# A change to a kernel

A Trainium2 kernel in Tile for eight cores. Each change is traced through the code before it is run; then its result is given, and at the end why.

## The inputs

From the reference program:

~~~python
D_MODEL = 1024
BATCH = 1
SEQ = 2048
DEPTH = 1
DELTA_HEAD_DIM = 128
DELTA_WIDTH = D_MODEL // 2
N_DELTA_HEADS = DELTA_WIDTH // DELTA_HEAD_DIM
SHORT_CONV = 5
CHUNK = 64
POOL_WINDOWS = (2, 4, 8, 16)
N_POOL_GROUPS = len(POOL_WINDOWS)
POOL_WIDTH = D_MODEL - DELTA_WIDTH
POOL_GROUP_DIM = POOL_WIDTH // N_POOL_GROUPS
MIX_WIDTH = DELTA_WIDTH + POOL_WIDTH
IN_COLS = 4 * DELTA_WIDTH + 4 * N_DELTA_HEADS + POOL_WIDTH
N_EXPERTS = 16
EC_CAPACITY = 2
EXPERT_FF = 2 * D_MODEL
RMS_EPS = 1e-6
kernel_name = 'hybrid_deltanet_pool_ecmoe_encoder'
_drawn_inputs = setup_float32
def setup_float32(seed: int = 0) -> dict:
    key = jax.random.key(0)
    ks = jax.random.split(key, 20)
    H = N_DELTA_HEADS
    nrm = lambda k, shape, fan_in: jax.random.normal(k, shape, jnp.float32) * (fan_in ** -0.5)
    gain = lambda k, shape: 1.0 + 0.02 * jax.random.normal(k, shape, jnp.float32)
    def dt_bias(k):
        dt = jnp.exp(jax.random.uniform(k, (DEPTH, H), jnp.float32, math.log(1e-3), math.log(1e-1)))
        return dt + jnp.log(-jnp.expm1(-dt))
    return {
        'x': jax.random.normal(ks[0], (BATCH, SEQ, D_MODEL), jnp.float32),
        'norm_mix_w': gain(ks[1], (DEPTH, D_MODEL)),
        'w_in': nrm(ks[2], (DEPTH, D_MODEL, IN_COLS), D_MODEL),
        'conv_w': nrm(ks[3], (DEPTH, SHORT_CONV, 3 * DELTA_WIDTH), SHORT_CONV),
        'a_log_fwd': jnp.log(jax.random.uniform(ks[4], (DEPTH, H), jnp.float32, 1.0, 16.0)),
        'dt_bias_fwd': dt_bias(ks[5]),
        'a_log_bwd': jnp.log(jax.random.uniform(ks[6], (DEPTH, H), jnp.float32, 1.0, 16.0)),
        'dt_bias_bwd': dt_bias(ks[7]),
        'head_norm_w': gain(ks[8], (DEPTH, DELTA_HEAD_DIM)),
        'pool_w': nrm(ks[9], (DEPTH, N_POOL_GROUPS, POOL_GROUP_DIM, POOL_GROUP_DIM), POOL_GROUP_DIM),
        'pool_scale': gain(ks[10], (DEPTH, POOL_WIDTH)),
        'w_out': nrm(ks[11], (DEPTH, MIX_WIDTH, D_MODEL), MIX_WIDTH),
        'norm_ffn_w': gain(ks[12], (DEPTH, D_MODEL)),
        'router_w': nrm(ks[13], (DEPTH, D_MODEL, N_EXPERTS), D_MODEL),
        'expert_w_gate': nrm(ks[14], (DEPTH, N_EXPERTS, D_MODEL, EXPERT_FF), D_MODEL),
        'expert_w_up': nrm(ks[15], (DEPTH, N_EXPERTS, D_MODEL, EXPERT_FF), D_MODEL),
        'expert_w_down': nrm(ks[16], (DEPTH, N_EXPERTS, EXPERT_FF, D_MODEL), EXPERT_FF),
        'norm_final_w': gain(ks[17], (D_MODEL,)),
    }
def setup_float32(seed=0):
    import zlib
    import numpy as np
    out = dict(_drawn_inputs(seed))
    spreads = {}
    factors = {'norm_mix_w': 3.033,
     'a_log_fwd': 3.184,
     'head_norm_w': 5.873,
     'pool_scale': 4.106,
     'norm_ffn_w': 4.433,
     'norm_final_w': 2.876}
    for name, (base, spread) in spreads.items():
        noise = np.random.default_rng([zlib.crc32(name.encode()), seed]).standard_normal(out[name].shape)
        drawn = base * np.exp(spread * noise) if base else spread * noise
        out[name] = __import__('jax').numpy.asarray(drawn.astype(out[name].dtype))
    for name, factor in factors.items():
        out[name] = (out[name] * factor).astype(out[name].dtype)
    return out
def setup_inputs():
    return {k: jnp.asarray(v).astype(jnp.bfloat16) for k, v in setup_float32(0).items()}
~~~

## The kernel

This version passes the check below. Parts that the changes do not touch are left out, as marked.

~~~python
import itertools
import numpy as np
from concourse import mybir, bass
from concourse.libnrt import PhysicalAddress, get_dma_mask_from_physical, logical_to_physical_core_id
BF = mybir.dt.bfloat16
F32 = mybir.dt.float32
H16 = mybir.dt.float16
U32 = mybir.dt.uint32
ALU = mybir.AluOpType
ACT = mybir.ActivationFunctionType
AX = mybir.AxisListType
C8 = ("core_a", "core_b", "hbm")
GROUPS = [list(range(8))]
EPS = 1e-6
OFFSET = 5
NSET = 3
STEPS = (2, -3, -8, -13, -18)
NWA, NWB = 4, 6
def input_shard_spec():
    w = (None, C8, None, None)
    return {"expert_w_gate": w, "expert_w_up": w, "expert_w_down": w}
def _consts():
    i = np.arange(128)
    row, col = i[:, None], i[None, :]
    lev = np.zeros((128, 7, 128), np.float32)
    for n, s in enumerate([1, 2, 4, 8, 16, 32, 64]):
        lev[:, n, :] = ((row // (2 * s)) == (col // (2 * s))) & ((row // s) % 2 == 1) & ((col // s) % 2 == 0)
    halo = np.ones((8, 16, 1), np.float32)
    halo[0, :8] = 0
    halo[7, 8:] = 0
    pw = np.zeros((3, 272, 4, 256), np.float32)
    for v, blk in enumerate((0, 1, 7)):
        for g, w in enumerate((2, 4, 8, 16)):
# ... lines 34 to 40 left out
    base = np.tile(256.0 * np.arange(8).reshape(8, 1, 1), (1, 128, 1))
    pos = np.zeros((128, 16, 2), np.float32)
    for c in range(16):
        pos[:, c, 0] = 2 * i + c % 2
        pos[:, c, 1] = c // 2
    rev = np.eye(128)[::-1]
    ij = np.concatenate([np.eye(128), rev], 1)
    misc = np.zeros((128, 256 + 128 + 32 + 896 + 256), np.float32)
    misc[:, 0:256] = np.arange(256)[None]
    misc[:, 256:384] = np.where(row < col, 0.0, -1.0)
    misc[:, 384:416] = pos.reshape(128, 32)
    misc[:, 416:1312] = lev.reshape(128, 896)
    misc[:, 1312:1568] = np.arange(256)[None] - 1000.0
    f = np.zeros((128, 4, 128), np.float32)
    f[:, 0] = rev
    f[:, 1] = row <= col
    f[:, 2] = np.where(col > row, 1e30, 0.0)
    sgn = np.tile(np.repeat([1.0, -1.0, 1.0, -1.0], 4)[None], (128, 1))
    f[:, 3, 0:16] = sgn
    return dict(ij=ij.astype(np.float16), cf=f.reshape(128, 512).astype(np.float32), halo=halo, base=base.astype(np.float32), pw=pw.astype(np.float16), misc=misc.astype(np.float16))
def kernel(tc, ins, outs):
    nc = tc.nc
    V, S, G, PE = nc.vector, nc.scalar, nc.gpsimd, nc.tensor
# ... lines 64 to 68 left out
    pw_d = nc.inline_tensor(cst["pw"], name="poolwin")
    misc_d = nc.inline_tensor(cst["misc"], name="miscc")
    hall_d = nc.dram_tensor("hall", [2048, 1024], H16)
    acc_d = nc.dram_tensor("acc", [2048, 1024], BF)
    pid = nc.partition_id()
    dirv = pid // 4
    with tc.sbuf_pool(name="sb", bufs=1) as sb, tc.psum_pool(name="ps", bufs=1) as ps:
        pool_u = tc.sbuf_pool(name="pu", bufs=1, side="right", reuse_waits="tile")
        su = pool_u.__enter__()
        pool_st = tc.sbuf_pool(name="pst", bufs=1, side="right", reuse_waits="tile")
        sst = pool_st.__enter__()
        pool_ab = tc.sbuf_pool(name="pab", bufs=1, reuse_waits="tile")
        sab = pool_ab.__enter__()
# ... lines 82 to 84 left out
        for lst, nm in ((Bz, "Bz"), (Zz, "Zz")):
            for j in range(NSET):
                lst.append(sst.tile([128, 6, 4, 128], H16, name=f"{nm}{j}"))
        S.preload_act_table_set("natural_log_exp_and_others")
        mh = sb.tile([128, 8], F32, name="mh")
        V.memset(mh[:], -0.5)
        epst = sb.tile([128, 1], F32, name="epst")
        V.memset(epst[:], EPS)
        def rsq(ap):
            G.tensor_tensor(out=ap, in0=ap, in1=mh[0:ap.shape[0], 0:ap.shape[1]], op=ALU.pow)
        def rsq_act(ap, n):
            S.activation(out=ap, in_=ap, func=ACT.Ln, scale=1.0 / n, bias=epst[0:ap.shape[0], :])
            S.activation(out=ap, in_=ap, func=ACT.Exp, scale=-0.5)
        def big(shape=(128, 512), dt=F32):
            return ps.tile(list(shape), dt, name="big", tag="big", bufs=5)
        x = ins["x"][0]
        xt = sb.tile([128, 2, 1024], BF, name="xt")
        xv = x[bass.ds(pid * 256, 256), :].rearrange("(i p) d -> p i d", p=128)
        xh = sa1.tile([16, 1024], BF, name="xh")
        ij = sb.tile([128, 256], H16, name="ij")
        ident, rev = ij[:, 0:128], ij[:, 128:256]
        vec = sb.tile([68, 128], BF, name="vec")
        hflag = sb.tile([16, 1], F32, name="hflag")
        nc.sync.dma_start(out=xt[:, 0, :], in_=xv[:, 0, :])
        nc.scalar.dma_start(out=ij[:], in_=ij_d[:, :])
        nc.sync.dma_start(out=xh[0:8, :], in_=x[bass.ds((pid * 256 + 2040) % 2048, 8), :])
        nc.sync.dma_start(out=xh[8:16, :], in_=x[bass.ds((pid * 256 + 256) % 2048, 8), :])
        nc.scalar.dma_start(out=vec[60:68, :], in_=ins["norm_mix_w"].rearrange("o (c p) -> (o c) p", p=128))
        nc.sync.dma_start(out=xt[:, 1, :], in_=xv[:, 1, :])
        nc.scalar.dma_start(out=vec[0:60, :], in_=ins["conv_w"][0].rearrange("s (c p) -> (s c) p", p=128))
        nc.scalar.dma_start(out=hflag[:], in_=halo_d[bass.ds(pid, 1), :, :].rearrange("o p f -> (o p) f"))
        alog = sa1.tile([128, 8], BF, name="alog")
        dtb = sa1.tile([128, 2, 2, 4], BF, name="dtb")
# ... lines 118 to 121 left out
        win = [(su if j >= 4 else sa1).tile([128, 8, n], BF, name=f"win{j}") for j, n in enumerate((512, 16, 512, 512, 512, 512))]
        wi = ins["w_in"][0].rearrange("(k p) c -> p k c", p=128)
        cols = (512, 2048, 1024, 0, 1536, 2064)
        for j, a in enumerate(cols):
            nc.sync.dma_start(out=win[j][:], in_=wi[:, :, a:a + win[j].shape[2]])
        wk, wab, wv, wq, wz, wu = win
        cf = sb.tile([128, 4, 128], F32, name="cf")
        G.dma_start(out=cf[:].rearrange("p a b -> p (a b)"), in_=cf_d[:, :])
        revf, trif = cf[:, 0, :], cf[:, 1, :]
        misc = sb.tile([128, 1568], H16, name="misc")
        G.dma_start(out=misc[:], in_=misc_d[:, :])
        iota, trm, pos, iom = misc[:, 0:256], misc[:, 256:384], misc[:, 384:416], misc[:, 1312:1568]
        lev = misc[:, 416:1312].rearrange("p (l s) -> p l s", l=7)
        base = sb.tile([128, 1], F32, name="base")
        G.dma_start(out=base[:], in_=base_d[bass.ds(pid, 1), :, :].rearrange("o p f -> (o p) f"))
        vec2 = sb.tile([13, 128], BF, name="vec2")
        G.dma_start(out=vec2[0:8, :], in_=ins["norm_ffn_w"].rearrange("o (c p) -> (o c) p", p=128))
        G.dma_start(out=vec2[8:9, :], in_=ins["head_norm_w"][:, :])
        G.dma_start(out=vec2[9:13, :], in_=ins["pool_scale"].rearrange("o (c p) -> (o c) p", p=128))
        rwt = sb.tile([128, 8, 16], BF, name="rwt")
        poolw = sb.tile([128, 4, 128], BF, name="poolw")
        pwin = su.tile([128, 3, 1024], H16, name="pwin")
        nc.sync.dma_start(out=poolw[:], in_=ins["pool_w"][0].rearrange("g c d -> c g d"))
        edge = (pid + 6) // 7 + pid // 7
        nc.sync.dma_start(out=pwin[:, 0:2, :], in_=pw_d[bass.ds(edge, 1), 0:256, :].rearrange("o (a p) f -> p (o a) f", p=128))
        nc.sync.dma_start(out=pwin[0:16, 2, :], in_=pw_d[bass.ds(edge, 1), 256:272, :].rearrange("o p f -> p (o f)"))
        nc.sync.dma_start(out=rwt[:], in_=ins["router_w"][0].rearrange("(k p) e -> p k e", p=128))
        ones_b = sb.tile([128, 128], H16, name="ones_b")
        V.memset(ones_b[:], 1.0)
        ones_f = sb.tile([128, 128], F32, name="ones_f")
        V.memset(ones_f[:], 1.0)
        ident_b = sb.tile([128, 128], BF, name="ident_b")
        maskb = sb.tile([128, 128], BF, name="maskb")
        G.tensor_copy(maskb[:], cf[:, 2, :])
        tri16 = sb.tile([128, 2, 128], H16, name="tri16")
        G.tensor_copy(tri16[:, 0], trif)
        G.tensor_scalar(out=tri16[:, 1], in0=trif, scalar1=-1.0, scalar2=None, op0=ALU.mult)
        def keep_warm(n):
            warm = big((128, 128))
            for j in range(n):
                PE.matmul(warm[:], lhsT=ones_b[:], rhs=ones_b[:], start=True, stop=True)
        E_ = mybir.EngineType
# ... lines 164 to 168 left out
        vecT = sb.tile([128, 68], F32, name="vecT")
        wmix = vecT[:, 60:68]
        diag = [(sa1 if w else sab).tile([128, 20, 128], H16, name=f"diag{w}") for w in range(3)]
        def diags(wch, eng):
            for h in range(4):
                for s in range(5):
                    j = 12 * s + 4 * wch + h
                    d = diag[wch][:, 4 * s + h, :]
                    e = eng[h]
                    if e is S:
                        S.mul(d, ident, vecT[:, j:j + 1])
                        continue
                    e.tensor_scalar(out=d, in0=ident, scalar1=vecT[:, j:j + 1], scalar2=None, op0=ALU.mult)
        junk = sb.tile([128, 1024], BF, name="junk")
        junk2 = sab.tile([128, 1024], BF, name="junk2")
        ss = sa1.tile([128, 4], F32, name="ss")
        V.memset(ss[:], 1.0)
        xn = sa1.tile([128, 2, 1024], H16, name="xn")
        xnh = sa1.tile([16, 1024], H16, name="xnh")
        xT = su.tile([128, 8, 272], H16, name="xT")
        S.activation(out=junk[:], in_=xt[:, 0, :], func=ACT.Square, accum_out=ss[:, 0:1])
        rsq_act(ss[:, 0:1], 1024)
        V.tensor_scalar(out=xn[:, 0, :], in0=xt[:, 0, :], scalar1=ss[:, 0:1], scalar2=None, op0=ALU.mult)
        V.scalar_tensor_tensor(out=junk2[:], in0=xt[:, 1, :], scalar=1.0, in1=xt[:, 1, :], op0=ALU.mult, op1=ALU.mult, accum_out=ss[:, 1:2])
# ... lines 193 to 197 left out
        S.activation(out=junk[0:16, :], in_=xh[:], func=ACT.Square, accum_out=ss[0:16, 2:3])
        rsq_act(ss[0:16, 2:3], 1024)
        xps = [big((128, 8, 128), H16) for i in range(3)]
        def norm_x(i):
            if i:
                V.tensor_scalar(out=xn[:, i, :], in0=xt[:, i, :], scalar1=ss[:, i:i + 1], scalar2=None, op0=ALU.mult)
            for k in range(8):
                PE.transpose(xps[i][:, k, :], xn[:, i, 128 * k:128 * k + 128], ident)
        def scale_x(i):
            V.tensor_tensor(out=xT[:, :, 8 + 128 * i:136 + 128 * i], in0=xps[i][:], in1=wmix.unsqueeze(2).broadcast_to([128, 8, 128]), op=ALU.mult)
# ... lines 208 to 211 left out
        V.tensor_tensor(out=ss[0:16, 2:3], in0=ss[0:16, 2:3], in1=hflag[:], op=ALU.mult)
# ... lines 213 to 219 left out
        V.tensor_tensor(out=xT[:, :, 0:8], in0=p[:, :, 0:8], in1=wmix.unsqueeze(2).broadcast_to([128, 8, 8]), op=ALU.mult)
        V.tensor_tensor(out=xT[:, :, 264:272], in0=p[:, :, 8:16], in1=wmix.unsqueeze(2).broadcast_to([128, 8, 8]), op=ALU.mult)
        keep_warm(6)
        Mg = sab.tile([128, 8, 2, 2], F32, name="Mg")
        nea = sa1.tile([128, 8], F32, name="nea")
        sp = sa1.tile([128, 3, 2, 16], F32, name="sp")
        gb = sa1.tile([128, 2, 2, 2, 4], F32, name="gb")
# ... lines 227 to 246 left out
        def gate_beta_rev():
            p = big((128, 2, 2, 4))
            PE.matmul(p[:], lhsT=revf, rhs=gb[:, :, 1], start=True, stop=True)
            for i in range(2):
                V.tensor_copy(Mg[:, 4:8, 1 - i].rearrange("p h w -> p w h"), p[:, i])
        Mk = sab.tile([128, 8, 2, 256], H16, name="Mk")
        Mq = sab.tile([128, 8, 2, 256], H16, name="Mq")
        pr = [(sa1 if w else sab).tile([128, 4, 260], H16, name=f"pr{w}") for w in range(3)]
        ssq = sab.tile([128, 2, 2, 4], F32, name="ssq")
        def proj(wch, w, hs):
            for h in hs:
                p = big((128, 260))
                for k in range(8):
                    PE.matmul(p[:], lhsT=w[:, k, 128 * h:128 * h + 128], rhs=xT[:, k, 6:266], start=(k == 0), stop=(k == 7))
                if h % 2:
                    S.copy(pr[wch][:, h, :], p[:])
                else:
                    V.tensor_copy(pr[wch][:, h, :], p[:])
        def conv(wch, i, out=None):
            p = big()
            for h in range(4):
                for s in range(5):
                    PE.matmul(p[:, 128 * h:128 * h + 128], lhsT=pr[wch][:, h, 128 * i + s:128 * i + s + 128], rhs=diag[wch][:, 4 * s + h, :], start=(s == 0), stop=(s == 4))
            if out is not None:
                S.activation(out=out, in_=p[:].rearrange("p (h d) -> p h d", h=4), func=ACT.Silu)
            return p
        def reverse(Mx, i, eng):
            p = big((128, 4, 128))
            PE.matmul(p[:], lhsT=rev, rhs=Mx[:, 0:4, i, 128:256], start=True, stop=True)
            if eng is S:
                S.copy(Mx[:, 4:8, 1 - i, 128:256], p[:])
            else:
                V.tensor_copy(Mx[:, 4:8, 1 - i, 128:256], p[:])
        sls = {}
        def conv_silu(wch, i):
            t = sab.tile([128, 4, 128], H16, name="sl", bufs=4)
            sls[wch, i] = t
            if wch:
                conv(wch, i, t[:])
                return
            p = conv(wch, i)
            th = sab.tile([128, 512], F32, name="th", bufs=2)
            S.activation(out=th[:], in_=p[:], func=ACT.Tanh, scale=0.5)
            V.scalar_tensor_tensor(out=t[:].rearrange("p h d -> p (h d)"), in0=th[:], scalar=1.0, in1=p[:], op0=ALU.add, op1=ALU.mult)
        def norms(wch):
            q = 1 if wch == 0 else 0
            for i in range(2):
                t = sls[wch, i]
                for h in range(4):
                    if q and h < 2:
                        S.activation(out=junk2[:, 128 * h:128 * h + 128], in_=t[:, h, :], func=ACT.Square, accum_out=ssq[:, q, i, h:h + 1])
                    else:
                        V.scalar_tensor_tensor(out=junk[:, 128 * h:128 * h + 128], in0=t[:, h, :], scalar=1.0, in1=t[:, h, :], op0=ALU.mult, op1=ALU.mult, accum_out=ssq[:, q, i, h:h + 1])
            sv = ssq[:, q].rearrange("p i h -> p (i h)")
            V.tensor_scalar(out=sv, in0=sv, scalar1=128.0 if q else 1.0, scalar2=512.0 * EPS if q else EPS, op0=ALU.mult, op1=ALU.add)
            rsq(sv)
        def scale_t(wch, Mx, tiles):
            q = 1 if wch == 0 else 0
            for i in tiles:
                if q:
                    qn = sab.tile([128, 4, 128], H16, name="qn", bufs=2)
                    dst = qn[:]
                else:
                    dst = Mx[:, 0:4, i, 128:256]
                for h in range(4):
                    if q and h > 1:
                        S.mul(dst[:, h, :], sls[wch, i][:, h, :], ssq[:, q, i, h:h + 1])
                    else:
                        V.tensor_scalar(out=dst[:, h, :], in0=sls[wch, i][:, h, :], scalar1=ssq[:, q, i, h:h + 1], scalar2=None, op0=ALU.mult)
                p, p2 = big((128, 4, 128)), big((128, 4, 128))
# ... lines 317 to 324 left out
        zs = sb.tile([128, 2, 512], H16, name="zs")
# ... lines 326 to 334 left out
        stk = sst.tile([128, 8, 512], H16, name="stk")
        stq = sst.tile([128, 8, 512], H16, name="stq")
        stg = sst.tile([128, 8, 4], F32, name="stg")
        def send(pairs):
            with tc.collective(replica_groups=GROUPS, shared_outs=[d[:] for d, _ in pairs], sems=len(pairs)) as cc:
                for (dst, src), sem in zip(pairs, cc.sems):
                    n = cc.remote_dma_broadcast_einops(dst[:], src[:].rearrange("p s i w -> p s (i w)"), remote_sem=sem, rearrange="R p S f -> S p R f")
                for (dst, src), sem in zip(pairs, cc.sems):
                    cc.wait_inc(sem, n, acquire=[dst[:]])
        send([(stg, Mg), (stk, Mk)])
        for j in range(1, NSET):
            for t in (Bz[j], Zz[j]):
                for h in range(2):
                    G.memset(t[:, 3 * h:3 * h + 3].rearrange("p l c s -> p (l c s)"), 0.0)
        slot_of = [dirv * (7 - 2 * b) + b if b < 4 else b - dirv * (2 * b - 7) for b in range(8)]
        for i in range(2):
            conv(2, i, Mq[:, 0:4, i, 128:256])
        S.preload_act_table_set("exp_and_others")
        proj(0, wq, range(2))
        G16 = sb.tile([128, 16, 2], F32, name="G16")
        for b in range(8):
            V.tensor_copy(G16[:, 2 * b:2 * b + 2, :].rearrange("p i w -> p (i w)"), stg[:].rearrange("p r f -> p (r f)")[:, bass.ds(slot_of[b] * 4, 4)])
        pg = ps.tile([128, 2, 16], F32, name="p4", tag="p4", bufs=2)
        PE.matmul(pg[:, 0, :], lhsT=trif, rhs=G16[:, :, 0], start=True, stop=True)
        PE.matmul(pg[:, 1, :], lhsT=ones_f[:], rhs=G16[:, :, 0], start=True, stop=True)
        ghl = sb.tile([128, 2, 16], H16, name="ghl")
        V.tensor_copy(ghl[:, 0, :], G16[:, :, 0])
        V.tensor_tensor(out=ghl[:, 1, :], in0=G16[:, :, 0], in1=ghl[:, 0, :], op=ALU.subtract)
        gg = sb.tile([128, 3, 16], F32, name="gg")
        V.tensor_copy(gg[:, 0, :], pg[:, 0, :])
        V.tensor_copy(gg[:, 2, :], pg[:, 1, :])
        V.tensor_tensor(out=gg[:, 1, :], in0=gg[:, 2, :], in1=gg[:, 0, :], op=ALU.subtract)
        bw = sb.tile([128, 2, 16], F32, name="bw")
        V.tensor_scalar(out=bw[:, 1, :], in0=G16[:, :, 1], scalar1=-1.0, scalar2=None, op0=ALU.mult)
        eg = sb.tile([128, 3, 16], F32, name="eg")
        S.activation(out=eg[:], in_=gg[:], func=ACT.Exp)
        proj(0, wq, (2, 3))
        eg16 = sb.tile([128, 16], H16, name="eg16")
        def rows(gi):
            prow = big((128, 4, 128))
            for c in range(4):
                n = 4 * gi + c
                for j in range(2):
                    PE.matmul(prow[:, c, :], lhsT=ghl[:, j, n:n + 1].broadcast_to([128, 128]), rhs=tri16[:, 0], start=(j == 0), stop=False)
                    PE.matmul(prow[:, c, :], lhsT=tri16[:, 1], rhs=ghl[:, j, n:n + 1].broadcast_to([128, 128]), start=False, stop=False)
                PE.matmul(prow[:, c, :], lhsT=ident_b[:], rhs=maskb[:], start=False, stop=True)
            E = sb.tile([128, 4, 128], H16, name="E", bufs=3)
            S.activation(out=E[:], in_=prow[:], func=ACT.Exp, scale=-1.0)
            return E
        Es = [rows(0)]
        Ks = []
        def fetch(gi):
            K = ks.tile([128, 4, 256], H16, name="K", bufs=4)
            for b in range(2):
                V.tensor_copy(K[:, 2 * b:2 * b + 2, :].rearrange("p i w -> p (i w)"), stk[:].rearrange("p r f -> p (r f)")[:, bass.ds(slot_of[2 * gi + b] * 512, 512)])
            Ks.append(K)
        ks = sst
        fetch(0)
        V.tensor_copy(eg16[:], eg[:, 0, :])
        V.tensor_tensor(out=bw[:, 0, :], in0=bw[:, 1, :], in1=eg[:, 0, :], op=ALU.mult)
        v2ps = big((128, 16), BF)
        PE.transpose(v2ps[:, 0:13], vec2[:, :], ident_b[0:13, 0:13])
        vecT2 = sb.tile([128, 13], F32, name="vecT2")
        V.tensor_copy(vecT2[:], v2ps[:, 0:13])
        wffn = vecT2[:, 0:8]
        whead = sb.tile([128, 1], F32, name="whead")
        V.tensor_scalar(out=whead[:], in0=vecT2[:, 8:9], scalar1=0.5, scalar2=None, op0=ALU.mult)
        wpool = vecT2[:, 9:13]
        ocT = sb.tile([128, 8, 256], H16, name="ocT")
        ut = su.tile([128, 3, 512], H16, name="ut")
        pd = su.tile([128, 4, 256], H16, name="pd")
        def p4():
            return ps.tile([128, 512], F32, name="p4", tag="p4", bufs=2)
        def zfill():
            for i in range(2):
                p = p4()
                for k in range(8):
                    PE.matmul(p[:], lhsT=xT[:, k, 8 + 128 * i:136 + 128 * i], rhs=wz[:, k, :], start=(k == 0), stop=(k == 7))
                    if k % 4 == 3:
                        yield
                zt_ = su.tile([128, 512], F32, name="zt_", bufs=1)
                S.activation(out=zt_[:], in_=p[:], func=ACT.Tanh, scale=0.5)
                V.scalar_tensor_tensor(out=zs[:, i, :], in0=zt_[:], scalar=1.0, in1=p[:], op0=ALU.add, op1=ALU.mult)
        def filler():
            for j in range(2):
                p = p4()
                for k in range(8):
                    PE.matmul(p[:], lhsT=xT[:, k, 128 * j:128 * j + 128], rhs=wu[:, k, :], start=(k == 0), stop=(k == 7))
                    if k % 4 == 3:
                        yield
                S.copy(ut[:, j, :], p[:])
            p = p4()
            for g in range(4):
                for k in range(8):
                    PE.matmul(p[:, 16 * g:16 * g + 16], lhsT=wu[:, k, 128 * g:128 * g + 128], rhs=xT[:, k, 256:272], start=(k == 0), stop=(k == 7))
            uh = su.tile([128, 64], H16, name="uh")
            V.tensor_copy(uh[:], p[:, 0:64])
            yield
            p = ps.tile([128, 512], H16, name="p4", tag="p4", bufs=2)
            for g in range(4):
                PE.transpose(p[0:16, 128 * g:128 * g + 128], uh[:, 16 * g:16 * g + 16], ident)
            S.copy(ut[0:16, 2, :], p[0:16, :])
            yield
            for h in range(2):
                p = p4()
                for g in (2 * h, 2 * h + 1):
                    for j in range(3):
                        m = 128 if j < 2 else 16
                        PE.matmul(p[:, 256 * (g % 2):256 * (g % 2) + 256], lhsT=ut[0:m, j, 128 * g:128 * g + 128], rhs=pwin[0:m, j, 256 * g:256 * g + 256], start=(j == 0), stop=(j == 2))
                yield
                S.copy(pd[:, 2 * h:2 * h + 2, :], p[:].rearrange("p (g t) -> p g t", g=2))
            for h in range(2):
                p = p4()
                for g in (2 * h, 2 * h + 1):
                    PE.matmul(p[:, 256 * (g % 2):256 * (g % 2) + 256], lhsT=poolw[:, g, :], rhs=pd[:, g, :], start=True, stop=True)
                yield
                for g in (2 * h, 2 * h + 1):
                    V.tensor_scalar(out=ocT[:, 4 + g, :], in0=p[:, 256 * (g % 2):256 * (g % 2) + 256], scalar1=wpool[:, g:g + 1], scalar2=None, op0=ALU.mult)
# ... lines 453 to 465 left out
        def load_w(after=None):
            j = len(wtile)
            if j < 24:
                if (j + 2) % (NWA + NWB) < NWA:
                    t = left["sw"].tile([128, 4096], BF, name="wt", tag="wt", bufs=NWA)
                else:
                    t = sw2.tile([128, 4096], BF, name="wt2", tag="wt2", bufs=NWB)
                k = 8 if j % 12 < 8 else 4
                tv = t[:].rearrange("p (k f) -> p k f", k=k)
                for h in range(2):
                    ld = nc.sync.dma_start(out=tv[:, k // 2 * h:k // 2 * (h + 1)], in_=wsrc[j][:, k // 2 * h:k // 2 * (h + 1)])
                    if after is not None:
                        tc.add_manual_dep(ld.ins, after.ins.name, mybir.DependencyInfo(mybir.DependencyClass.Sync, mybir.DependencyReason.DATA), reason="messages first")
                wtile.append(t)
        left = {}
        def btail():
            conv_silu(0, 0)
            conv_silu(0, 1)
            yield
            norms(0)
            yield
            reverse(Mq, 0, S)
            reverse(Mq, 1, S)
            yield
            yield
            scale_t(0, Mq, [0])
            yield
            scale_t(0, Mq, [1])
            send([(stq, Mq)])
            pool_ab.__exit__(None, None, None)
            left["w"] = tc.sbuf_pool(name="pw", bufs=1, reuse_waits="tile")
            left["sw"] = sw = left["w"].__enter__()
            for j in range(2):
                wout.append(sw.tile([128, 4, 1024], BF, name="wt", tag="wt", bufs=NWA))
            for gi in range(4):
                t = sc.tile([128, 4, 256], H16, name=f"Qg{gi}")
                for b in range(2):
                    if gi == 0:
                        continue
                    nc.sync.dma_start(out=t[:, 2 * b:2 * b + 2, :].rearrange("p i w -> p (i w)"), in_=stq[:].rearrange("p r f -> p (r f)")[:, bass.ds(slot_of[2 * gi + b] * 512, 512)])
                Qg.append(t)
            for j in range(2):
                nc.sync.dma_start(out=wout[j][:], in_=ins["w_out"][0, 512 * j:512 * j + 512].rearrange("(k p) c -> p k c", p=128))
            zt = sw.tile([128, 1024], BF, name="zt")
            G.memset(zt[:], 0.0)
            nc.sync.dma_start(out=acc_d[:, :].rearrange("(a p) d -> p a d", p=128), in_=zt[:].unsqueeze(1).broadcast_to([128, 16, 1024]))
            for j in range(NWA - 2):
                load_w()
        o_all = sb.tile([128, 8, 256], H16, name="o_all")
        def half(ap, l, odd):
            return ap.rearrange("p c (b two s) -> p c b two s", two=2, s=2 ** l)[:, :, :, odd, :]
        res = {}
        def group(gi):
            if gi:
                Es.append(rows(gi))
                yield
            E = Es[gi]
            Bs, Zs = Bz[gi % NSET], Zz[gi % NSET]
            n0 = 4 * gi
            if gi:
                fetch(gi)
            K = Ks[gi]
            kt = lambda c: K[:, c, 0:128]
            kk_ = lambda c: K[:, c, 128:256]
            pkk = big((128, 4, 128))
            for c in range(4):
                PE.matmul(pkk[:, c, :], lhsT=kt(c), rhs=kt(c), start=True, stop=True)
            if gi:
                yield
            L = sc.tile([128, 4, 128], H16, name="L", bufs=3)
# ... lines 536 to 538 left out
            T = sc.tile([128, 4, 128], H16, name="T", bufs=4)
            V.tensor_tensor(out=T[:], in0=L[:], in1=lev[:, 0:1, :].broadcast_to([128, 4, 128]), op=ALU.mult)
            V.tensor_tensor(out=T[:], in0=T[:], in1=ident.unsqueeze(1).broadcast_to([128, 4, 128]), op=ALU.add)
            def mask(l):
                (V if l < 4 else G).tensor_tensor(out=half(Bs[:, l - 1], l, 0), in0=half(L[:], l, 0), in1=half(lev[:, l:l + 1, :], l, 0).broadcast_to([128, 4, 64 >> l, 2 ** l]), op=ALU.mult)
# ... lines 544 to 547 left out
            TT = sc.tile([128, 4, 128], H16, name="TT", bufs=4)
# ... lines 549 to 553 left out
            for l in range(1, 7):
                B, Z = Bs[:, l - 1], Zs[:, l - 1]
# ... lines 556 to 564 left out
                if l < 6:
# ... lines 566 to 578 left out
                    if l == 1:
                        kd = sc.tile([128, 4, 128], H16, name="kd", bufs=4)
                        for c in range(4):
                            G.tensor_scalar(out=kd[:, c, :], in0=kk_(c), scalar1=eg[:, 1, n0 + c:n0 + c + 1], scalar2=None, op0=ALU.mult)
                    if l == 2:
                        kw = sc.tile([128, 4, 128], H16, name="kw", bufs=2)
                        for c in range(4):
                            S.mul(kw[:, c, :], kk_(c), bw[:, 0, n0 + c:n0 + c + 1])
                    if l == 3:
# ... lines 588 to 590 left out
                        et = sc.tile([128, 4, 128], H16, name="et", bufs=2)
                        S.copy(et[:], pet[:])
                    if l == 4:
                        Q = Qg[gi]
# ... lines 595 to 600 left out
                        ER = sc.tile([128, 4, 128], H16, name="ER", bufs=2)
                        S.copy(ER[:], per[:])
                        vb = sc.tile([128, 4, 128], H16, name="vb", bufs=4)
                        for c in range(4):
                            G.tensor_scalar(out=vb[:, c, :], in0=Q[:, c, 128:256], scalar1=G16[:, n0 + c, 1:2], scalar2=None, op0=ALU.mult)
                    if l == 5:
# ... lines 607 to 609 left out
                        A = sc.tile([128, 4, 128], H16, name="A", bufs=4)
                        V.tensor_tensor(out=A[:], in0=pqk[:], in1=et[:], op=ALU.mult)
                        qe = sc.tile([128, 4, 128], H16, name="qe", bufs=4)
# ... lines 613 to 622 left out
            wT = sc.tile([128, 4, 128], H16, name="wT", bufs=4)
            S.copy(wT[:], pw[:])
            res[gi] = (TT, wT, kd, vb, A, qe)
        def scan():
            S_b = S_f = None
            for n in range(16):
                gi, c = n // 4, n % 4
                while gi not in res:
                    yield False
                TT, wT, kd, vb, A, qe = res[gi]
                first = n == 0
                p4 = ps.tile([128, 2, 128], F32, name="p4", tag="p4", bufs=2)
                po = ps.tile([128, 128], F32, name="po", tag="po", bufs=1)[:]
                pv, pS = (p4[:, j, :] for j in range(2))
                PE.matmul(pv, lhsT=TT[:, c, :], rhs=vb[:, c, :], start=True, stop=first)
                if not first:
                    PE.matmul(pv, lhsT=wT[:, c, :], rhs=S_b[:], start=False, stop=True)
                    PE.matmul(po, lhsT=qe[:, c, :], rhs=S_b[:], start=True, stop=False)
                vn = sc.tile([128, 128], H16, name="vn", bufs=2)
                S.copy(vn[:], pv)
                yield True
                PE.matmul(pS, lhsT=kd[:, c, :], rhs=vn[:], start=True, stop=True)
                PE.matmul(po, lhsT=A[:, c, :], rhs=vn[:], start=first, stop=True)
                if n < 15:
                    Sn_b = sc.tile([128, 128], H16, name="S_b", bufs=2)
                    Sn_f = sc.tile([128, 128], F32, name="S_f", bufs=2)
                    for t in (Sn_b, Sn_f):
                        if first:
                            V.tensor_copy(t[:], pS)
                        else:
                            V.scalar_tensor_tensor(out=t[:], in0=S_f[:], scalar=eg[:, 2, n:n + 1], in1=pS, op0=ALU.mult, op1=ALU.add)
                dst = o_all[:].rearrange("p r f -> p (r f)")[:, bass.ds(slot_of[n // 2] * 256 + 128 * (n % 2), 128)]
                S.copy(dst, po)
                S_b, S_f = Sn_b, Sn_f
                yield True
        pws = {}
        def late():
            for i in range(2):
                for dh in range(2):
                    p = big()
                    pws[i, dh] = p
                    PE.matmul(p[:], lhsT=ident_b[:], rhs=xt[:, i, 512 * dh:512 * dh + 512], start=True, stop=False)
                    yield
                    for k in range(4, 8):
                        PE.matmul(p[:], lhsT=ocT[:, k, 128 * i:128 * i + 128], rhs=wout[1][:, k - 4, 512 * dh:512 * dh + 512], start=False, stop=False)
                        yield
        live, sg, fl, lt, rnd, nxt = [], scan(), itertools.chain(btail(), filler(), zfill()), late(), 0, 0
        done = False
        while not done:
            if nxt < 4 and rnd >= OFFSET * nxt:
                live.append(group(nxt))
                nxt += 1
            done = next(sg, None) is None
            for g_ in list(live):
                if g_ is not live[0] and g_ is live[-1]:
                    done = next(sg, None) is None
                try:
                    next(g_)
                except StopIteration:
                    live.remove(g_)
            keep_warm(2 if rnd > 7 else 4)
            next(fl, None)
            if nxt == 4 and not live:
                next(lt, None)
            rnd += 1
        for _ in fl:
            pass
        S.preload_act_table_set("natural_log_exp_and_others")
        for _ in lt:
            pass
        pool_c.__exit__(None, None, None)
# ... lines 694 to 701 left out
        oo = sc.tile([128, 8, 256], H16, name="oo")
# ... lines 703 to 706 left out
        hn = sh_.tile([128, 2, 1024], H16, name="hn")
        hs = sh_.tile([128, 4], F32, name="hs")
        wrow = sc.tile([128, 1024], BF, name="wrow")
        nc.gpsimd.dma_start(out=wrow[:], in_=ins["norm_ffn_w"][0:1, :].partition_broadcast(128))
        stp = sh_.tile([128, 5, 32], F32, name="stp")
        for j in range(5):
            V.tensor_scalar(out=stp[:, j, :], in0=iota[:, 1:33], scalar1=2.0 ** STEPS[j], scalar2=None, op0=ALU.mult)
        rwf = sc.tile([128, 8, 16], F32, name="rwf")
        rws = sc.tile([128, 2, 8, 16], BF, name="rws")
        V.tensor_tensor(out=rwf[:], in0=rwt[:], in1=wffn.unsqueeze(2).broadcast_to([128, 8, 16]), op=ALU.mult)
        V.tensor_copy(rws[:, 0], rwf[:])
        V.tensor_tensor(out=rws[:, 1], in0=rwf[:], in1=rws[:, 0], op=ALU.subtract)
        zero = sc.tile([128, 32], H16, name="zero")
        V.memset(zero[:], 0.0)
        lo = sc.tile([128, 2], F32, name="lo")
        V.memset(lo[:], -104.0)
        r8 = sc.tile([128, 2, 4], F32, name="r8")
        pos_ = []
        for i in range(2):
            p = ps.tile([128, 4, 128], F32, name="p4", tag="p4", bufs=2)
# ... lines 727 to 730 left out
        h16 = sh_.tile([128, 2, 1024], H16, name="h16")
        h16w = sc.tile([128, 2, 1024], H16, name="h16w")
        hT = sc.tile([128, 8, 256], H16, name="hT")
        lg = sc.tile([128, 2, 16], F32, name="lg")
        mx = sb.tile([128, 4], F32, name="mx")
        lp = sc.tile([128, 8, 2, 2], F32, name="lp")
        ogs, pts = [], []
        ogs = []
        for i in range(2):
# ... lines 740 to 742 left out
            og = sc.tile([128, 4, 128], H16, name="og", bufs=2)
# ... lines 744 to 749 left out
        def oturn(i):
            pt = ps.tile([128, 4, 128], H16, name="po", tag="po", bufs=1) if i == 0 else ps.tile([128, 4, 128], H16, name="p4", tag="p4", bufs=2)
            for h in range(4):
                PE.transpose(pt[:, h, :], ogs[i][:, h, :], ident)
            S.mul(ocT[:, 0:4, 128 * i:128 * i + 128], pt[:], whead[:])
        def wo(i, dh):
            p = pws[i, dh]
            for k in range(4):
                PE.matmul(p[:], lhsT=ocT[:, k, 128 * i:128 * i + 128], rhs=wout[0][:, k, 512 * dh:512 * dh + 512], start=False, stop=(k == 3))
            if dh:
                V.tensor_copy(h16[:, i, 512:1024], p[:])
            else:
                S.copy(h16[:, i, 0:512], p[:])
        def hturn(i):
            pt = ps.tile([128, 8, 128], H16, name="p4", tag="p4", bufs=2)
            for k in range(8):
                PE.transpose(pt[:, k, :], h16[:, i, 128 * k:128 * k + 128], ident)
            V.tensor_copy(hT[:, :, 128 * i:128 * i + 128], pt[:])
        def hsum(i):
            S.activation(out=junk[:], in_=h16[:, i, :], func=ACT.Square, accum_out=hs[:, i:i + 1])
            rsq_act(hs[:, i:i + 1], 1024)
        def logits(i):
            pl = big((128, 16))
            for k in range(8):
                for j in range(2):
                    PE.matmul(pl[:, 0:16], lhsT=hT[:, k, 128 * i:128 * i + 128], rhs=rws[:, j, k, :], start=(k + j == 0), stop=(k + j == 8))
            V.tensor_scalar(out=lg[:, i, :], in0=pl[:, 0:16], scalar1=hs[:, i:i + 1], scalar2=None, op0=ALU.mult)
            V.tensor_reduce(out=mx[:, i:i + 1], in_=lg[:, i, :], axis=AX.X, op=ALU.max)
            V.tensor_scalar(out=lg[:, i, :], in0=lg[:, i, :], scalar1=mx[:, i:i + 1], scalar2=None, op0=ALU.subtract)
            le = sc.tile([128, 16], F32, name="le", bufs=2)
            S.activation(out=le[:], in_=lg[:, i, :], func=ACT.Exp, accum_out=mx[:, 2 + i:3 + i])
            S.activation(out=mx[:, 2 + i:3 + i], in_=mx[:, 2 + i:3 + i], func=ACT.Ln)
        def logp(i):
            V.tensor_scalar(out=lp[:, :, i, :], in0=lg[:, i, :].rearrange("p (s e) -> p s e", e=2), scalar1=mx[:, 2 + i:3 + i], scalar2=-104.0, op0=ALU.subtract, op1=ALU.max)
# ... lines 784 to 790 left out
        V.tensor_tensor(out=h16w[:, 0, :], in0=h16[:, 0, :], in1=wrow[:], op=ALU.mult)
# ... lines 792 to 799 left out
        V.tensor_tensor(out=h16w[:, 1, :], in0=h16[:, 1, :], in1=wrow[:], op=ALU.mult)
        for i in range(2):
            S.mul(hn[:, i, :], h16w[:, i, :], hs[:, i:i + 1])
        LP = sb.tile([128, 8, 4], F32, name="LP")
# ... lines 804 to 813 left out
        gp = sc.tile([128, 2, 16], F32, name="gp")
        S.activation(out=gp[:], in_=Lc.rearrange("p c e -> p e c"), func=ACT.Exp)
        vals = sc.tile([128, 2, 16, 4], H16, name="vals")
# ... lines 817 to 819 left out
        G.tensor_tensor(out=vals[:, :, :, 3], in0=gp[:], in1=vals[:, :, :, 2], op=ALU.subtract)
        ge = sc.tile([128, 2, 31], F32, name="ge")
        js = sc.tile([128, 2], F32, name="js")
        cmps, cnts = {}, {}
        def compare(rnd, e):
            t = sc.tile([128, 16, 31], H16, name=f"cmp{e}")
            V.scalar_tensor_tensor(out=t[:], in0=Lc[:, :, e].unsqueeze(2).broadcast_to([128, 16, 31]), scalar=lo[:, e:e + 1], in1=stp[:, rnd, 0:31].unsqueeze(1).broadcast_to([128, 16, 31]), op0=ALU.subtract, op1=ALU.is_ge)
            p = big((128, 31))
            for c in range(16):
                PE.matmul(p[:], lhsT=ones_b[:], rhs=t[:, c, :], start=(c == 0), stop=(c == 15))
            cnts[e] = p
        def refine(rnd, e):
            last = V.scalar_tensor_tensor(out=ge[:, e], in0=cnts[e][:], scalar=255.5, in1=ones_f[:, 0:31], op0=ALU.is_ge, op1=ALU.mult, accum_out=js[:, e:e + 1])
            V.scalar_tensor_tensor(out=lo[:, e:e + 1], in0=js[:, e:e + 1], scalar=2.0 ** STEPS[rnd], in1=lo[:, e:e + 1], op0=ALU.mult, op1=ALU.add)
            return last
        mm = sc.tile([128, 2, 2, 16], H16, name="mm")
        cum = sc.tile([128, 2, 32], H16, name="cum")
        sel = sc.tile([128, 2, 2, 16], H16, name="sel")
        slot = sc.tile([128, 2, 16], F32, name="slot")
        idx = sb.tile([128, 4], U32, name="idx")
        gate = sb.tile([128, 4], F32, name="gate")
        tid = sb.tile([128, 2], F32, name="tid")
        tall = sb.tile([128, 8, 2], F32, name="tall")
        def mark(e):
            for a, v in ((0, 2.0 ** STEPS[-1]), (1, 0.0)):
                V.tensor_scalar(out=mm[:, e, a], in0=Lc[:, :, e], scalar1=lo[:, e:e + 1], scalar2=v, op0=ALU.subtract, op1=ALU.is_ge)
            V.tensor_tensor(out=mm[:, e, 1], in0=mm[:, e, 1], in1=mm[:, e, 0], op=ALU.subtract)
            mf = mm[:, e].rearrange("p a c -> p (a c)")
            V.tensor_tensor_scan(out=cum[:, e], data0=mf, data1=zero[:], initial=0.0, op0=ALU.add, op1=ALU.add)
            p = big((128, 32))
            PE.matmul(p[:], lhsT=trm, rhs=mf, start=True, stop=False)
            PE.matmul(p[:], lhsT=ones_b[:], rhs=cum[:, e], start=False, stop=True)
            V.scalar_tensor_tensor(out=sel[:, e].rearrange("p a c -> p (a c)"), in0=p[:], scalar=-1000.0, in1=mf, op0=ALU.add, op1=ALU.mult)
            V.tensor_tensor(out=slot[:, e], in0=sel[:, e, 0], in1=sel[:, e, 1], op=ALU.add)
        xts = []
        def choose(e):
            oh = sc.tile([128, 16, 256], H16, name="oh", bufs=2)
            far = sc.tile([128, 2, 256], BF, name="far")
# ... lines 858 to 865 left out
            iv = sc.tile([128, 2, 4], F32, name="iv", bufs=2)
# ... lines 867 to 878 left out
        def gather(e):
            for s in range(2):
                t = sh_.tile([128, 1024], H16, name="xs", bufs=2)
                G.indirect_dma_start(out=t[:], out_offset=None, in_=hall_d[:, :], in_offset=bass.IndirectOffsetOnAxis(ap=idx[:, 2 * e + s:2 * e + s + 1], axis=0))
                xs[e, s] = t
        def turn(e):
            xsT = sh_.tile([128, 8, 256], H16, name="xsT", bufs=2)
            for s in range(2):
                pt = big((128, 8, 128), H16)
                for k in range(8):
                    PE.transpose(pt[:, k, :], xs[e, s][:, 128 * k:128 * k + 128], ident)
                V.tensor_copy(xsT[:, :, 128 * s:128 * s + 128], pt[:])
            xts.append(xsT)
        for e in range(2):
            compare(0, e)
        for rnd in range(5):
# ... lines 895 to 918 left out
        wfin = se.tile([128, 1024], BF, name="wfin")
        nc.scalar.dma_start(out=wfin[:], in_=ins["norm_final_w"][None, :].partition_broadcast(128))
        for e in range(2):
            xsT = xts[e]
            hh = se.tile([128, 16, 256], BF, name="hh", bufs=1)
            for f4 in range(4):
                wg = wtile[12 * e + 2 * f4][:].rearrange("p (k f) -> p k f", k=8)
                wu = wtile[12 * e + 2 * f4 + 1][:].rearrange("p (k f) -> p k f", k=8)
                for fo in range(4):
# ... lines 928 to 934 left out
                    sg = se.tile([128, 256], BF, name="sg", bufs=2)
# ... lines 936 to 943 left out
            for s in range(2):
                y = se.tile([128, 1024], BF, name="y", bufs=1)
# ... lines 946 to 953 left out
            mo = se.tile([128, 2048], BF, name="mo")
# ... lines 955 to 959 left out
        V.tensor_scalar(out=tall[:], in0=tall[:], scalar1=base[:], scalar2=None, op0=ALU.subtract)
        mine = se.tile([128, 8, 2, 256], BF, name="mine")
# ... lines 962 to 967 left out
        h_t = se.tile([128, 2, 1024], F32, name="h_t")
        yp = [se.tile([128, 512], BF, name=f"yp{j}") for j in range(4)]
        ya = [se.tile([128, 8, 512], BF, name=f"ya{j}") for j in range(4)]
# ... lines 971 to 987 left out
        fin = [sf.tile([128, 7, 512], BF, name=f"fin{j}") for j in range(4)]
        fo_ = se.tile([128, 2, 1024], BF, name="fo")
        sq = se.tile([128, 2, 2], F32, name="sq")
        pcs = {}
        def pick(i, dh, ss_):
            if (i, dh) not in pcs:
                pcs[i, dh] = big()
            p = pcs[i, dh]
            for s in ss_:
                for r in range(8):
                    PE.matmul(p[:], lhsT=mine[:, r, s, 128 * i:128 * i + 128], rhs=ya[2 * dh + s][:, r, :], start=(s + r == 0), stop=(s + r == 8))
            if 1 not in ss_:
                return
            hv_ = h_t[:, i, 512 * dh:512 * dh + 512]
            V.tensor_tensor(out=hv_, in0=p[:], in1=hv_, op=ALU.add)
            S.activation(out=junk[:, 0:512], in_=hv_, func=ACT.Square, accum_out=sq[:, i, dh:dh + 1])
        def finish(i):
            V.tensor_tensor(out=sq[:, i, 0:1], in0=sq[:, i, 0:1], in1=sq[:, i, 1:2], op=ALU.add)
            rsq_act(sq[:, i, 0:1], 1024)
            for d in range(2):
                V.scalar_tensor_tensor(out=fo_[:, i, 512 * d:512 * d + 512], in0=h_t[:, i, 512 * d:512 * d + 512], scalar=sq[:, i, 0:1], in1=wfin[:, 512 * d:512 * d + 512], op0=ALU.mult, op1=ALU.mult)
# ... lines 1009 to 1042 left out
~~~

## The check

Each version is built for the chip and then run in the instruction-level simulator with its race detector on. The run must end, and the outputs must be finite and agree with the reference within bounds. A version can fail by a data race, a semaphore race, a deadlock, NaN or inf, wrong values, a read of memory that it has not written, or a refusal by the build. The simulator fills memory that was never written with NaN and refuses most reads of bytes that still belong to an earlier tile. Tile gives a tile its slot at its first write; tiles of one tag take their slots in the order in which the code first writes them, while other ready work may be reordered; a deadlock over slots is found when the kernel is built.

## Change 1, to the kernel above

~~~diff
--- before.py
+++ after.py
@@ -45,12 +45,13 @@
         pos[:, c, 1] = c // 2
     rev = np.eye(128)[::-1]
     ij = np.concatenate([np.eye(128), rev], 1)
-    misc = np.zeros((128, 256 + 128 + 32 + 896 + 256), np.float32)
+    misc = np.zeros((128, 1584), np.float32)
     misc[:, 0:256] = np.arange(256)[None]
     misc[:, 256:384] = np.where(row < col, 0.0, -1.0)
     misc[:, 384:416] = pos.reshape(128, 32)
     misc[:, 416:1312] = lev.reshape(128, 896)
     misc[:, 1312:1568] = np.arange(256)[None] - 1000.0
+    misc[:, 1568:1584] = (row % 32 == np.arange(16)[None]) * np.where(row < 64, 1.0, 256.0)
     f = np.zeros((128, 4, 128), np.float32)
     f[:, 0] = rev
     f[:, 1] = row <= col
@@ -128,7 +129,7 @@
         cf = sb.tile([128, 4, 128], F32, name="cf")
         G.dma_start(out=cf[:].rearrange("p a b -> p (a b)"), in_=cf_d[:, :])
         revf, trif = cf[:, 0, :], cf[:, 1, :]
-        misc = sb.tile([128, 1568], H16, name="misc")
+        misc = sb.tile([128, 1584], H16, name="misc")
         G.dma_start(out=misc[:], in_=misc_d[:, :])
         iota, trm, pos, iom = misc[:, 0:256], misc[:, 256:384], misc[:, 384:416], misc[:, 1312:1568]
         lev = misc[:, 416:1312].rearrange("p (l s) -> p l s", l=7)
@@ -285,7 +286,7 @@
                 conv(wch, i, t[:])
                 return
             p = conv(wch, i)
-            th = sab.tile([128, 512], F32, name="th", bufs=2)
+            th = sab.tile([128, 512], F32, name="th", bufs=1)
             S.activation(out=th[:], in_=p[:], func=ACT.Tanh, scale=0.5)
             V.scalar_tensor_tensor(out=t[:].rearrange("p h d -> p (h d)"), in0=th[:], scalar=1.0, in1=p[:], op0=ALU.add, op1=ALU.mult)
         def norms(wch):
@@ -372,12 +373,15 @@
         eg16 = sb.tile([128, 16], H16, name="eg16")
         def rows(gi):
             prow = big((128, 4, 128))
-            for c in range(4):
-                n = 4 * gi + c
-                for j in range(2):
-                    PE.matmul(prow[:, c, :], lhsT=ghl[:, j, n:n + 1].broadcast_to([128, 128]), rhs=tri16[:, 0], start=(j == 0), stop=False)
-                    PE.matmul(prow[:, c, :], lhsT=tri16[:, 1], rhs=ghl[:, j, n:n + 1].broadcast_to([128, 128]), start=False, stop=False)
-                PE.matmul(prow[:, c, :], lhsT=ident_b[:], rhs=maskb[:], start=False, stop=True)
+            if gi:
+                PE.matmul(prow[:], lhsT=Lx[:], rhs=Rx[:, 4 * gi - 4:4 * gi, :], start=True, stop=False)
+                PE.matmul(prow[:], lhsT=ident_b[:], rhs=maskb[:].unsqueeze(1).broadcast_to([128, 4, 128]), start=False, stop=True)
+            else:
+                for c in range(4):
+                    for j in range(2):
+                        PE.matmul(prow[:, c, :], lhsT=ghl[:, j, c:c + 1].broadcast_to([128, 128]), rhs=tri16[:, 0], start=(j == 0), stop=False)
+                        PE.matmul(prow[:, c, :], lhsT=tri16[:, 1], rhs=ghl[:, j, c:c + 1].broadcast_to([128, 128]), start=False, stop=False)
+                    PE.matmul(prow[:, c, :], lhsT=ident_b[:], rhs=maskb[:], start=False, stop=True)
             E = sb.tile([128, 4, 128], H16, name="E", bufs=3)
             S.activation(out=E[:], in_=prow[:], func=ACT.Exp, scale=-1.0)
             return E
@@ -477,12 +481,33 @@
                     if after is not None:
                         tc.add_manual_dep(ld.ins, after.ins.name, mybir.DependencyInfo(mybir.DependencyClass.Sync, mybir.DependencyReason.DATA), reason="messages first")
                 wtile.append(t)
+        Gz = sst.tile([128, 4, 32], F32, name="Gz")
+        V.memset(Gz[:], 0.0)
+        Hh = sst.tile([128, 2, 128], H16, name="Hh")
+        Lx = sst.tile([128, 128], H16, name="Lx")
+        V.memset(Lx[0:64, :], 256.0)
+        Rx = sst.tile([128, 12, 128], H16, name="Rx")
+        ind = misc[:, 1572:1584]
+        def gc_rows():
+            V.tensor_scalar(out=Gz[:, :, 0:16], in0=G16[:, :, 0].unsqueeze(1).broadcast_to([128, 4, 16]), scalar1=2.0 ** -8, scalar2=None, op0=ALU.mult)
+            gT = big((128, 128))
+            PE.matmul(gT[:], lhsT=Gz[:].rearrange("p a b -> p (a b)"), rhs=trif, start=True, stop=True)
+            V.tensor_copy(Hh[:, 0], gT[:])
+            V.tensor_tensor(out=Hh[:, 1], in0=gT[:], in1=Hh[:, 0], op=ALU.subtract)
+            for j in range(2):
+                a = 64 + 32 * j
+                S.mul(Lx[a:a + 32, :], Hh[a:a + 32, j], -1.0)
+            G.tensor_copy(Rx[64:128], ind[64:128].unsqueeze(2).broadcast_to([64, 12, 128]))
+            for j in range(2):
+                a = 32 * j
+                G.tensor_tensor(out=Rx[a:a + 32], in0=Hh[a:a + 32, j:j + 1].broadcast_to([32, 12, 128]), in1=ind[a:a + 32].unsqueeze(2).broadcast_to([32, 12, 128]), op=ALU.mult)
         left = {}
         def btail():
             conv_silu(0, 0)
             conv_silu(0, 1)
             yield
             norms(0)
+            gc_rows()
             yield
             reverse(Mq, 0, S)
             reverse(Mq, 1, S)
@@ -506,9 +531,10 @@
                 Qg.append(t)
             for j in range(2):
                 nc.sync.dma_start(out=wout[j][:], in_=ins["w_out"][0, 512 * j:512 * j + 512].rearrange("(k p) c -> p k c", p=128))
-            zt = sw.tile([128, 1024], BF, name="zt")
+            zt = sw.tile([128, 512], BF, name="zt")
             G.memset(zt[:], 0.0)
-            nc.sync.dma_start(out=acc_d[:, :].rearrange("(a p) d -> p a d", p=128), in_=zt[:].unsqueeze(1).broadcast_to([128, 16, 1024]))
+            for h in range(2):
+                nc.sync.dma_start(out=acc_d[:, 512 * h:512 * h + 512].rearrange("(a p) d -> p a d", p=128), in_=zt[:].unsqueeze(1).broadcast_to([128, 16, 512]))
             for j in range(NWA - 2):
                 load_w()
         o_all = sb.tile([128, 8, 256], H16, name="o_all")
@@ -666,7 +692,8 @@
                     for k in range(4, 8):
                         PE.matmul(p[:], lhsT=ocT[:, k, 128 * i:128 * i + 128], rhs=wout[1][:, k - 4, 512 * dh:512 * dh + 512], start=False, stop=False)
                         yield
-        live, sg, fl, lt, rnd, nxt = [], scan(), itertools.chain(btail(), filler(), zfill()), late(), 0, 0
+        bt = btail()
+        live, sg, fl, lt, rnd, nxt = [], scan(), itertools.chain(filler(), zfill()), late(), 0, 0
         done = False
         while not done:
             if nxt < 4 and rnd >= OFFSET * nxt:
@@ -680,8 +707,9 @@
                     next(g_)
                 except StopIteration:
                     live.remove(g_)
-            keep_warm(2 if rnd > 7 else 4)
-            next(fl, None)
+            next(bt, None)
+            if next(fl, 0) == 0:
+                keep_warm(2)
             if nxt == 4 and not live:
                 next(lt, None)
             rnd += 1
~~~

### Trace

1. Hunks in order.
 - `_consts`: `misc` widens from 1568 to 1584 columns. Columns 1568:1584 hold an indicator, `row % 32 == n`, scaled by 1 for rows below 64 and by 256 above.
 - `misc` tile: 1584 fp16 columns, 32 more bytes per partition in `sb`.
 - `th`: `bufs` 2 to 1 in `sab`.
 - `rows(gi)`: for `gi > 0`, two 512-column matmuls from `Lx`, `Rx` and the mask replace the 20 small ones. `gi == 0` keeps the old form.
 - New `sst` tiles `Gz`, `Hh`, `Lx`, `Rx`, and `gc_rows()`, which takes one `big` bank and is called in `btail` after `norms(0)`.
 - `zt`: 512 columns, with two DMAs into the column halves of `acc_d`.
 - `btail` becomes its own iterator `bt`, so `filler` and `zfill` start at round 0. `keep_warm` runs only once `fl` is exhausted.

2. Constants. The slices in use end at 1568, and the new block is 1568:1584. `ind = misc[:, 1572:1584]` is columns n = 4..15 of the indicator, twelve of them, matching the 12 in `Rx`. The values 1 and 256 are exact in fp16. The tile and the inline tensor have the same width, so the DMA shapes agree.

3. Does the new product equal the old rows?
 - Old: `lhsT=ghl` broadcast with `rhs=tri16[:, 0]` gives gc_n[s], the sum of g over p <= s. `tri16[:, 1]` as lhsT gives -gc_n[m]. So prow[m,s] = gc_n[s] - gc_n[m] + mask.
 - New: `Gz[:, b, n]` = g_n/256 for n < 16, and 0 for n = 16..31. With `lhsT=Gz`, `rhs=trif`, row 32b+n of `gT` is gc_n/256, in four copies. `Hh[:, 0]` is the fp16 high part and `Hh[:, 1]` the remainder.
 - Rows 0..31: Lx = 256 and Rx = Hh0 * [k = n], giving the high part of gc_n[s]. Rows 32..63 use Hh1. Rows 64..95: Lx = -Hh0 over m and Rx = 256 * [k%32 = n], giving -gc_n[m]. Rows 96..127 use Hh1.
 - The sum is the same expression with the same sign.

4. Indices. At gi = 1, `Rx[:, 0:4]` is n = 4..7. At gi = 2, 4:8 is n = 8..11. At gi = 3, 8:12 is n = 12..15. gi = 0 keeps its own branch, where `c` equals the old `n`. Nothing is off by one.

5. Are all 128 contracted rows written, and finite?
 - `Lx[0:64]` is memset, and `S.mul` writes 64:96 and 96:128. `Rx` gets 0:32 and 32:64 from the two `tensor_tensor` calls and 64:128 from the copy.
 - Rows with k%32 in 16..31 have Hh = 0, because `Gz` is memset before its 0:16 columns are filled and those columns of `Gz` stay zero. The indicator is zero there too. No NaN times zero can arise from unwritten bytes.

6. Does fp16 overflow or lose too much?
 - `a_log_fwd` is scaled by 3.184, so exp(a_log) can reach about exp(2.77 * 3.184), near 6800. If g averaged 6800, 128 tokens would give about 870,000; divided by 256 that is 3400, well under fp16's range. That is what the 2^-8 is for.
 - High plus low parts carry about 22 bits. At gc near 87,000 the scaled value is 340, the remainder at most 0.125, and the error after times 256 is about 0.008, the size of an fp32 ulp there. An extreme total of a million would give about 0.1, where most entries of `E` are already zero.
 - For gc near 1, the remainder is an fp16 subnormal with error about 3e-8, or 8e-6 after scaling. On the diagonal, the four operands cancel up to fp32 summation. The exact gate formula is left out in `gate_beta`, but nothing printed points to a larger magnitude. Values hold.

7. PSUM flags. The first matmul covers all 512 fp32 columns, exactly one bank, with `start=True`; the mask matmul covers the same columns with `start=False`. The Trainium skill's PSUM page says `first_mm` clears the written bank's bits and a later write adds where they are set. The whole bank is written first, so the mask adds everywhere. There is a single group in the bank.

8. Operand legality. `Lx` and `Rx` are both fp16, and the mask pair is both bf16. The mask's middle step of 0 is an ordinary free step. Partition ranges begin at 0, 32, 64 and 96. `V.tensor_tensor` for Hh1 has one PSUM input. The GpSimd ops read only from `Hh` and `misc`, in SBUF, so GpSimd never touches PSUM here, and each pair of `tensor_tensor` inputs starts on the same partition. `Gz` and `trif` are both fp32, like the existing `pg` matmul.

9. Who writes before whom? `bt` resumes once a round: round 0 `conv_silu`, round 1 `norms` plus `gc_rows`, round 2 the reverses, round 3 empty, round 4 `scale_t(0, Mq, [0])`, round 5 the send and the rest. `group(1)` starts at `OFFSET * 1 = 5`, so `rows(1)` is traced after `gc_rows`. `G16` is filled before the loop. The tracked dependencies then carry the reads.

10. Does moving `bt` alter when `Qg` and `wout` exist? The old chain also spent rounds 0..5 in `btail`, finishing it on the sixth resume. The order within a round (scan, groups, then `bt`) is unchanged. `Qg` is appended in the same round as before.

11. Can early `filler` run before its inputs or lock the `p4` slots?
 - `xT`, `wu`, `wz`, `pwin`, `poolw`, `wpool`, `ocT`, `ut` and `pd` are all made before the loop. `pg` is copied out earlier.
 - `filler` and `zfill` hold at most one `p4` across a yield, consumed before the next is requested. The scan also holds one: its `pS` is read before the next `n`. Two slots suffice at a first, middle or last trip.
 - Yields: 2+2+1+1+2+2 from `filler`, 4 from `zfill`, 14 in total. Each yields `None`, and `None == 0` is false, so `keep_warm(2)` starts only on exhaustion. `late` is untouched.

12. `big`, 5 banks. `gT` is written and read at once by two V ops, then free. It is traced at round 1, when only group 0 is live and `norms` holds no bank. Group bodies are partly left out, but `scale_t` takes two banks at once in later rounds, a heavier demand. No cycle appears.

13. `th` with one slot: the second Tanh waits for the first `scalar_tensor_tensor`, which needs only its own bank and `t`; `sl` has four slots. The chain ends.

14. `zt`: each DMA writes [128,16,512], and the halves 0:512 and 512:1024 cover every column of `acc_d`. The source is fully memset. Later accesses to `acc_d` are left out, but the whole tensor is still written under that name and tracked.

15. Space. New `sst` bytes: 512 + 512 + 256 + 3072 = 4352, plus 32 in `sb`. `pab` sums to about 36,064 and falls by 2048 to 34,016. `pw` was 4*8192 + 2048 = 34,816 and becomes 33,792. The left region's larger phase therefore shrinks by 2048, and 2336 must come from slack. The total also depends on the `sc` and `sa1` tiles and is not formed here. `K` is still allocated from `sst` in later groups, so that pool is open.

16. Weighing. The algebra, coverage, order, flags and slots close. The riskiest new access is the read of `Lx` and `Rx` in `rows(1)`, closed by `gc_rows()` in round 1 ahead of `rnd >= OFFSET * nxt`. What remains is an unformed space total and slight extra rounding. The forecast is a pass.

Verdict before the run: it passes the check (chance of passing: 82 in 100).

### Result

The version passed the check.

## Why change 1 passed

A near version produced NaN or inf:

~~~text
concourse.bass_interp.WorkerFailure: Worker process crashed during simulation: 2 (exit code 1)
Worker 2 raised bass_rust.NonfiniteError: Hh_762 has 348 nonfinite elements, 8.49609375%
~~~

From that version to this one:

~~~diff
--- before.py
+++ after.py
@@ -52,5 +52,5 @@
     misc[:, 416:1312] = lev.reshape(128, 896)
     misc[:, 1312:1568] = np.arange(256)[None] - 1000.0
-    misc[:, 1568:1584] = row % 32 == np.arange(16)[None]
+    misc[:, 1568:1584] = (row % 32 == np.arange(16)[None]) * np.where(row < 64, 1.0, 256.0)
     f = np.zeros((128, 4, 128), np.float32)
     f[:, 0] = rev
@@ -486,9 +486,9 @@
         Hh = sst.tile([128, 2, 128], H16, name="Hh")
         Lx = sst.tile([128, 128], H16, name="Lx")
-        V.memset(Lx[0:64, :], 1.0)
+        V.memset(Lx[0:64, :], 256.0)
         Rx = sst.tile([128, 12, 128], H16, name="Rx")
         ind = misc[:, 1572:1584]
         def gc_rows():
-            V.tensor_copy(Gz[:, :, 0:16], G16[:, :, 0].unsqueeze(1).broadcast_to([128, 4, 16]))
+            V.tensor_scalar(out=Gz[:, :, 0:16], in0=G16[:, :, 0].unsqueeze(1).broadcast_to([128, 4, 16]), scalar1=2.0 ** -8, scalar2=None, op0=ALU.mult)
             gT = big((128, 128))
             PE.matmul(gT[:], lhsT=Gz[:].rearrange("p a b -> p (a b)"), rhs=trif, start=True, stop=True)
~~~

The fragile place is `V.tensor_copy(Hh[:, 0], gT[:])`, which puts an fp32 running sum of 128 gate values into fp16. The fp16 format ends at 65504. The `a_log_fwd` factor 3.184 allows exp(a_log) near 6800, so sums far above that limit are possible.

The near version copied `G16` into `Gz` unscaled. Its message, "Hh_762 has 348 nonfinite elements, 8.49609375%", gives 348/0.0849609375 = 4096 elements, which is 32 × 128: the shape of the operand `Hh[a:a+32, j]`. The instruction is not named; likely it is one of the reads of that slice. An infinite high part also makes the remainder infinite.

The passing version multiplies by `scalar1=2.0 ** -8`, which moves the limit to 65504 × 256, about 16.8 million, an average of about 131,000 per token. The scale, a power of two, is undone exactly: `V.memset(Lx[0:64, :], 256.0)` on rows 0 to 63, and the factor 256 of the indicator on rows 64 to 127. Operands stay fp16 and the matmul sums in fp32. The earlier `rows` never met the limit: it split each single g into `ghl` and let the matmul form the sum, which reaches PSUM in fp32. On a chip: not run.

The trace in hindsight. The forecast was right. Step 6 decided it: "divided by 256 that is 3400, well under fp16's range. That is what the 2^-8 is for", with step 3 showing that the scale cancels on both halves. Step 16 names the read of `Lx` and `Rx` in `rows(1)` as the riskiest, but the near run broke on the range closed in step 6. Step 6 took 6800 as the average of g although `gate_beta` is left out; the result settles that the scaled sums stay finite on these inputs. Step 15 did not form the space total, and the result settles that the space suffices.

To carry over. When a change stores a running sum in fp16 where the old code stored only its terms, bound the largest sum against 65504 and check that any scale is undone on every operand that carries it.
